# Mixer schedule rebalancing: placement of one weight split, the MoBA output transposes and the router-logit matmuls

A Trainium2 kernel in raw Bass, reviewed for correctness before it was run.

## The reference

~~~python
import jax, jax.numpy as jnp
from jax import lax
import numpy as np
D_MODEL = 1024
BATCH = 1
SEQ = 256
DEPTH = 1
MEM_LEN = 256
EPS = 1e-5
NEG = -1e30
RET_HEADS = 4
RET_DK = 64
RET_DV = 128
RET_CHUNK = 128
MOBA_HEADS = 8
MOBA_HD = 64
MOBA_BLOCK = 256
MOBA_TOPK = 3
MOBA_QCHUNK = 32
MEM_HEADS = 4
MEM_HD = 128
N_BRANCH = 3
N_EXPERTS = 32
TOP_K = 4
D_FF = D_MODEL
SWIGLU_LIMIT = 7.0
SWIGLU_ALPHA = 1.702
MOE_BLOCK = 256
RET_Q = RET_HEADS * RET_DK
RET_V = RET_HEADS * RET_DV
MOBA_W = MOBA_HEADS * MOBA_HD
MEM_W = MEM_HEADS * MEM_HD
IN_SPLITS = (RET_Q, RET_Q, RET_V, RET_V, MOBA_W, MOBA_W, MOBA_W, MEM_W, N_BRANCH * D_MODEL)
D_IN = sum(IN_SPLITS)
SPLIT_POINTS = tuple(int(v) for v in np.cumsum(IN_SPLITS)[:-1])
kernel_name = "hybrid_retention_moba_memory_moe"
def rms_norm(x, g):
    xf = x.astype(jnp.float32)
    y = xf * lax.rsqrt(jnp.mean(xf * xf, axis=-1, keepdims=True) + EPS)
    return (y * g.astype(jnp.float32)).astype(x.dtype)
def retention(q, k, v):
    B, S, H, dk = q.shape
    dv = v.shape[-1]
    C = RET_CHUNK
    nc = S // C
    log_g = jnp.log1p(-jnp.exp2(-5.0 - jnp.arange(H, dtype=jnp.float32)))
    i = jnp.arange(C, dtype=jnp.float32)
    diff = i[:, None] - i[None, :]
    decay_in = jnp.where(diff >= 0, jnp.exp(jnp.maximum(diff, 0.0)[None] * log_g[:, None, None]), 0.0).astype(q.dtype)
    decay_k = jnp.exp((C - 1 - i)[:, None] * log_g[None, :]).astype(q.dtype)
    decay_q = jnp.exp((i + 1)[:, None] * log_g[None, :]).astype(q.dtype)
    decay_chunk = jnp.exp(C * log_g).astype(v.dtype)
    qc = q.reshape(B, nc, C, H, dk)
    kc = k.reshape(B, nc, C, H, dk)
    vc = v.reshape(B, nc, C, H, dv)
    scores = jnp.einsum("bnihd,bnjhd->bnhij", qc, kc) * decay_in
    intra = jnp.einsum("bnhij,bnjhe->bnihe", scores, vc)
    upd = jnp.einsum("bnjhd,bnjhe->nbhde", kc * decay_k[:, :, None], vc)
    def step(state, u):
        return decay_chunk[None, :, None, None] * state + u, state
    _, prev = lax.scan(step, jnp.zeros((B, H, dk, dv), v.dtype), upd)
    cross = jnp.einsum("bnihd,nbhde->bnihe", qc * decay_q[:, :, None], prev)
    return (intra + cross).reshape(B, S, H, dv)
def moba_attention(q, k, v):
    B, H, S, d = q.shape
    BS = MOBA_BLOCK
    QC = MOBA_QCHUNK
    nb = -(-S // BS)
    n_sel = min(MOBA_TOPK, nb)
    pad = ((0, 0), (0, 0), (0, nb * BS - S), (0, 0))
    kb = jnp.pad(k, pad).reshape(B, H, nb, BS, d)
    vb = jnp.pad(v, pad).reshape(B, H, nb, BS, d)
    k_mean = jnp.mean(kb.astype(jnp.float32), axis=3)
    q_blk = jnp.arange(S) // BS
    gate = jnp.einsum("bhsd,bhnd->bhsn", q.astype(jnp.float32), k_mean)
    past = jnp.arange(nb)[None, :] < q_blk[:, None]
    gate = jnp.where(past, gate, -jnp.inf)
    _, idx = lax.top_k(gate, n_sel)
    valid = idx < q_blk[:, None]
    slopes = jnp.exp2(-8.0 * (jnp.arange(H, dtype=jnp.float32) + 1.0) / H)
    scale = d ** -0.5
    nq = S // QC
    q_ch = q.reshape(B, H, nq, QC, d).transpose(2, 0, 1, 3, 4)
    idx_ch = idx.reshape(B, H, nq, QC, n_sel).transpose(2, 0, 1, 3, 4)
    valid_ch = valid.reshape(B, H, nq, QC, n_sel).transpose(2, 0, 1, 3, 4)
    starts = jnp.arange(nq, dtype=jnp.int32) * QC
    bi = jnp.arange(B)[:, None, None, None]
    hi = jnp.arange(H)[None, :, None, None]
    kpos = jnp.arange(BS)
    def chunk(args):
        qc, idc, vld, start = args
        t = start + jnp.arange(QC)
        bid = start // BS
        k_own = lax.dynamic_index_in_dim(kb, bid, axis=2, keepdims=False)
        v_own = lax.dynamic_index_in_dim(vb, bid, axis=2, keepdims=False)
        dist_own = (t[:, None] - (bid * BS + kpos)[None, :]).astype(jnp.float32)
        sc_own = jnp.einsum("bhqd,bhkd->bhqk", qc, k_own).astype(jnp.float32) * scale - slopes[:, None, None] * dist_own
        sc_own = jnp.where(dist_own >= 0, sc_own, NEG)
        k_sel = kb[bi, hi, idc]
        v_sel = vb[bi, hi, idc]
        dist_sel = (t[None, None, :, None, None] - (idc[..., None] * BS + kpos)).astype(jnp.float32)
        sc_sel = jnp.einsum("bhqd,bhqjkd->bhqjk", qc, k_sel).astype(jnp.float32) * scale - slopes[None, :, None, None, None] * dist_sel
        sc_sel = jnp.where(vld[..., None], sc_sel, NEG)
        sc = jnp.concatenate([sc_own, sc_sel.reshape(B, H, QC, n_sel * BS)], axis=-1)
        p = jax.nn.softmax(sc, axis=-1).astype(v.dtype)
        p_own = p[..., :BS]
        p_sel = p[..., BS:].reshape(B, H, QC, n_sel, BS)
        return jnp.einsum("bhqk,bhkd->bhqd", p_own, v_own) + jnp.einsum("bhqjk,bhqjkd->bhqd", p_sel, v_sel)
    out = lax.map(chunk, (q_ch, idx_ch, valid_ch, starts))
    return out.transpose(1, 0, 3, 2, 4).reshape(B, S, H * d)
def hybrid_mixer(x, mem, g_mix, w_in, b_gate, g_ret_out, g_moba_q, g_moba_k, g_mem, w_mem_kv, g_mem_q, g_mem_k, w_br_ret, w_br_moba, w_br_mem, w_out):
    B, S, D = x.shape
    h = rms_norm(x, g_mix)
    rq, rk, rv, rg, mq, mk, mv, cq, gl = jnp.split(h @ w_in, SPLIT_POINTS, axis=-1)
    o_ret = retention(rq.reshape(B, S, RET_HEADS, RET_DK), rk.reshape(B, S, RET_HEADS, RET_DK) * (RET_DK ** -0.5), rv.reshape(B, S, RET_HEADS, RET_DV))
    o_ret = (rms_norm(o_ret, g_ret_out) * jax.nn.silu(rg.reshape(B, S, RET_HEADS, RET_DV))).reshape(B, S, RET_V)
    qm = rms_norm(mq.reshape(B, S, MOBA_HEADS, MOBA_HD), g_moba_q).transpose(0, 2, 1, 3)
    km = rms_norm(mk.reshape(B, S, MOBA_HEADS, MOBA_HD), g_moba_k).transpose(0, 2, 1, 3)
    vm = mv.reshape(B, S, MOBA_HEADS, MOBA_HD).transpose(0, 2, 1, 3)
    o_moba = moba_attention(qm, km, vm)
    M = mem.shape[1]
    mk_, mv_ = jnp.split(rms_norm(mem, g_mem) @ w_mem_kv, 2, axis=-1)
    qc = rms_norm(cq.reshape(B, S, MEM_HEADS, MEM_HD), g_mem_q)
    kc = rms_norm(mk_.reshape(B, M, MEM_HEADS, MEM_HD), g_mem_k)
    vc = mv_.reshape(B, M, MEM_HEADS, MEM_HD)
    sc = jnp.einsum("bshd,bmhd->bhsm", qc, kc).astype(jnp.float32) * (MEM_HD ** -0.5)
    p = jax.nn.softmax(sc, axis=-1).astype(vc.dtype)
    o_mem = jnp.einsum("bhsm,bmhd->bshd", p, vc).reshape(B, S, MEM_W)
    gates = jax.nn.sigmoid((gl + b_gate).astype(jnp.float32)).astype(x.dtype).reshape(B, S, N_BRANCH, D)
    y = gates[:, :, 0] * (o_ret @ w_br_ret) + gates[:, :, 1] * (o_moba @ w_br_moba) + gates[:, :, 2] * (o_mem @ w_br_mem)
    return x + y @ w_out
def moe_ffn(x, g_ffn, w_router, b_router, w_mlp1, b_mlp1, w_mlp2, b_mlp2):
    B, S, D = x.shape
    N = B * S
    xt = rms_norm(x, g_ffn).reshape(N, D)
    logits = (xt @ w_router + b_router).astype(jnp.float32)
    top_v, top_e = lax.top_k(logits, TOP_K)
    wts = jax.nn.softmax(top_v, axis=-1).astype(x.dtype)
    P = N * TOP_K
    T = MOE_BLOCK
    e_flat = top_e.reshape(P)
    tok_flat = jnp.arange(P, dtype=jnp.int32) // TOP_K
    w_flat = wts.reshape(P)
    order = jnp.argsort(e_flat)
    e_sorted = e_flat[order]
    tok_sorted = tok_flat[order]
    w_sorted = w_flat[order]
    counts = jnp.bincount(e_flat, length=N_EXPERTS)
    starts = jnp.cumsum(counts) - counts
    padded = ((counts + T - 1) // T) * T
    pad_ends = jnp.cumsum(padded)
    pad_starts = pad_ends - padded
    dest = pad_starts[e_sorted] + (jnp.arange(P) - starts[e_sorted])
    NB = -(-P // T) + N_EXPERTS
    R = NB * T
    slot_tok = jnp.full((R,), N, dtype=jnp.int32).at[dest].set(tok_sorted)
    slot_w = jnp.zeros((R,), x.dtype).at[dest].set(w_sorted)
    block_e = jnp.minimum(jnp.searchsorted(pad_ends, jnp.arange(NB) * T, side="right"), N_EXPERTS - 1)
    x_pad = jnp.concatenate([xt, jnp.zeros((1, D), xt.dtype)], axis=0)
    xb = x_pad[slot_tok].reshape(NB, T, D)
    def expert_block(args):
        xblk, e = args
        hdn = xblk @ w_mlp1[e] + b_mlp1[e]
        x_glu = jnp.minimum(hdn[:, ::2], SWIGLU_LIMIT)
        x_lin = jnp.clip(hdn[:, 1::2], -SWIGLU_LIMIT, SWIGLU_LIMIT)
        act = x_glu * jax.nn.sigmoid(SWIGLU_ALPHA * x_glu) * (x_lin + 1.0)
        return act @ w_mlp2[e] + b_mlp2[e]
    yb = lax.map(expert_block, (xb, block_e)).reshape(R, D) * slot_w[:, None]
    y = jnp.zeros((N + 1, D), x.dtype).at[slot_tok].add(yb)[:N]
    return x + y.reshape(B, S, D)
def setup_inputs(seed: int = 0) -> dict:
    key = jax.random.key(seed)
    ks = jax.random.split(key, 24)
    f32 = jnp.float32
    def nrm(k, shape, fan_in):
        return jax.random.normal(k, shape, f32) * (fan_in ** -0.5)
    def gain(k, shape):
        return 1.0 + 0.02 * jax.random.normal(k, shape, f32)
    L = DEPTH
    return {
        "x": jax.random.normal(ks[0], (BATCH, SEQ, D_MODEL), f32),
        "mem": jax.random.normal(ks[1], (BATCH, MEM_LEN, D_MODEL), f32),
        "g_mix": gain(ks[2], (L, D_MODEL)),
        "w_in": nrm(ks[3], (L, D_MODEL, D_IN), D_MODEL),
        "b_gate": 0.01 * jax.random.normal(ks[4], (L, N_BRANCH * D_MODEL), f32),
        "g_ret_out": gain(ks[5], (L, RET_DV)),
        "g_moba_q": gain(ks[6], (L, MOBA_HD)),
        "g_moba_k": gain(ks[7], (L, MOBA_HD)),
        "g_mem": gain(ks[8], (L, D_MODEL)),
        "w_mem_kv": nrm(ks[9], (L, D_MODEL, 2 * MEM_W), D_MODEL),
        "g_mem_q": gain(ks[10], (L, MEM_HD)),
        "g_mem_k": gain(ks[11], (L, MEM_HD)),
        "w_br_ret": nrm(ks[12], (L, RET_V, D_MODEL), RET_V),
        "w_br_moba": nrm(ks[13], (L, MOBA_W, D_MODEL), MOBA_W),
        "w_br_mem": nrm(ks[14], (L, MEM_W, D_MODEL), MEM_W),
        "w_out": nrm(ks[15], (L, D_MODEL, D_MODEL), D_MODEL),
        "g_ffn": gain(ks[16], (L, D_MODEL)),
        "w_router": nrm(ks[17], (L, D_MODEL, N_EXPERTS), D_MODEL),
        "b_router": 0.01 * jax.random.normal(ks[18], (L, N_EXPERTS), f32),
        "w_mlp1": nrm(ks[19], (L, N_EXPERTS, D_MODEL, 2 * D_FF), D_MODEL),
        "b_mlp1": 0.01 * jax.random.normal(ks[20], (L, N_EXPERTS, 2 * D_FF), f32),
        "w_mlp2": nrm(ks[21], (L, N_EXPERTS, D_FF, D_MODEL), D_FF),
        "b_mlp2": 0.01 * jax.random.normal(ks[22], (L, N_EXPERTS, D_MODEL), f32),
    }
def reference(x, mem, g_mix, w_in, b_gate, g_ret_out, g_moba_q, g_moba_k, g_mem, w_mem_kv, g_mem_q, g_mem_k, w_br_ret, w_br_moba, w_br_mem, w_out, g_ffn, w_router, b_router, w_mlp1, b_mlp1, w_mlp2, b_mlp2):
    for l in range(DEPTH):
        x = hybrid_mixer(x, mem, g_mix[l], w_in[l], b_gate[l], g_ret_out[l], g_moba_q[l], g_moba_k[l], g_mem[l], w_mem_kv[l], g_mem_q[l], g_mem_k[l], w_br_ret[l], w_br_moba[l], w_br_mem[l], w_out[l])
        x = moe_ffn(x, g_ffn[l], w_router[l], b_router[l], w_mlp1[l], b_mlp1[l], w_mlp2[l], b_mlp2[l])
    return x
_drawn_inputs = setup_inputs
def setup_inputs(seed=0):
    import zlib
    import numpy as np
    out = dict(_drawn_inputs(seed))
    spreads = {}
    factors = {'b_gate': 3.87,
     'g_moba_q': 11.473,
     'g_moba_k': 2.851,
     'g_mem': 4.56,
     'g_mem_q': 2.995,
     'g_mem_k': 2.812,
     'b_mlp1': 21.599,
     'b_mlp2': 24.789,
     'g_ret_out': 5.028,
     'b_router': 3.814,
     'g_ffn': 2.829}
    for name, (base, spread) in spreads.items():
        noise = np.random.default_rng([zlib.crc32(name.encode()), seed]).standard_normal(out[name].shape)
        drawn = base * np.exp(spread * noise) if base else spread * noise
        out[name] = __import__('jax').numpy.asarray(drawn.astype(out[name].dtype))
    for name, factor in factors.items():
        out[name] = (out[name] * factor).astype(out[name].dtype)
    return out
~~~

## The kernel before

This version passed the check below.

Parts that the change does not touch are left out, as marked.

~~~python
import concourse.bass as bass
from concourse import mybir
from contextlib import ExitStack
F32 = mybir.dt.float32
F32R = mybir.dt.float32r
I32 = mybir.dt.int32
U32 = mybir.dt.uint32
ALU = mybir.AluOpType
ACT = mybir.ActivationFunctionType
AX = mybir.AxisListType
P = 128
S = 256
TT = S // P
D = 1024
KC = D // P
EPS = 1e-5
RET_H, RET_DK, RET_DV = 4, 64, 128
MOBA_H, MOBA_HD = 8, 64
MEM_H, MEM_HD = 4, 128
NE = 32
TOPK = 4
FF2 = 2 * D
LIMIT, ALPHA = 7.0, 1.702
SL = 64
MISC = 4 * P + 128
MAX_ITEMS = NE + (S * TOPK) // SL
G_COLS = 512
GROUPS = [("rqk", KC), ("mq", KC), ("mk", KC), ("cq", KC), ("ck", KC), ("cv", KC), ("rv", KC), ("mv", KC), ("rg", KC)]
GROUPS += [(f"gate{i}", KC) for i in range(6)]
BRANCH_ORDER = [(n, br) for n in range(2) for br in ("moba", "ret", "mem")]
GROUPS += [(f"br_{br}{n}", 4) for n, br in BRANCH_ORDER]
GROUPS += [(f"out{n}", KC) for n in range(2)]
GI = {name: i for i, (name, _) in enumerate(GROUPS)}
W_IN_COL = {"rqk": 0, "rv": 512, "rg": 1024, "mq": 1536, "mk": 2048, "mv": 2560, "cq": 3072,
            **{f"gate{i}": 3584 + 512 * i for i in range(6)}}
UNITS = [(g, hk) for g, (_, kc) in enumerate(GROUPS) for hk in range(kc // 4)]
N_MIX = len(UNITS)
UNITS_DONE = [sum(1 for (gg, _) in UNITS if gg <= g) for g in range(len(GROUPS))]
RING = 6
MIX_RING = 4
NATIVE_GROUPS = ("rqk",)
SPLIT_UNITS = [m for m, (g, _) in enumerate(UNITS) if GROUPS[g][0] not in NATIVE_GROUPS]
MIX_HL = 2
SPLIT_3 = SPLIT_UNITS.index(UNITS_DONE[GI["gate5"]])
HI_SLOT = [k % MIX_HL if k < SPLIT_3 else (k - SPLIT_3 + MIX_HL) % (MIX_HL + 1) for k in range(len(SPLIT_UNITS))]
HI_LAST = [max([i for i in range(k) if HI_SLOT[i] == HI_SLOT[k]], default=None) for k in range(len(SPLIT_UNITS))]
assert N_MIX % MIX_RING == 0 and HI_SLOT[SPLIT_3 - 1] == MIX_HL - 1
W1U, W2U = 8, 4
IU = W1U + W2U
NATIVE = {1, 4, 9}
NATIVE_0 = {3, 6}
HL = 3
SPLIT = [u for u in range(IU) if u not in NATIVE]
SPLIT_0 = [u for u in range(W1U) if u not in NATIVE_0]
W2_SPLIT = [u for u in SPLIT if u >= W1U]
W2_NATIVE = [u for u in NATIVE if u >= W1U]
assert len(SPLIT) % HL == 0 and IU % RING == 0 and len(SPLIT_0) == len(SPLIT) - len(W2_SPLIT) and SPLIT_0[:HL] == list(range(HL))
Q_GROUPS = ["rqk", "mq", "mk", "cq", "ck"]
HEADS = [("moba", h) for h in range(MOBA_H)] + [("mem", h) for h in range(MEM_H)]
NH = len(HEADS)
SLOTS = ["mv", "rg"] + [f"gate{i}" for i in range(6)]
def schedule():
    def splits(g, which=(0, 1)):
        units = [m for m in SPLIT_UNITS if UNITS[m][0] == g]
        return [("split", m) for i, m in enumerate(units) if i in which]
    def tasks(*keys):
        return [("task",) + key for key in keys]
    tiles = range(TT)
    between = {"rqk": tasks(*[("hT", 1, t, kk) for t in tiles for kk in range(2)]),
               "mq": tasks(*[("qT", "rqk", t) for t in tiles]),
               "mk": tasks(*[("qT", "mq", t) for t in tiles], ("ret_s", 0), ("ret_s", 1)),
               "cq": tasks(*[("qT", "mk", t) for t in tiles]),
               "ck": tasks(*[("qT", "cq", t) for t in tiles]),
               "cv": tasks(*[("qT", "ck", t) for t in tiles]),
               "rv": tasks(("ret_o", 0), ("ret_s", 2), ("ret_s", 3))}
    steps = tasks(*[("hT", 0, t, kk) for t in tiles for kk in range(2)])
    for g in ("rqk", "mq", "mk", "cq", "ck", "cv", "rv"):
        steps += splits(GI[g] + 1) + [("group", g)] + between[g]
    for s, g in enumerate(SLOTS):
        last = g == SLOTS[-1]
        steps += splits(GI[g] + 1) + splits(GI[g] + 2) if last else splits(GI[g] + 1, (0,))
        steps += [("group", g)]
        if g == "mv":
            steps += tasks(("ret_o", 1))
        steps += tasks(*[("pv", a) for a in (2 * s - 4, 2 * s - 3) if 0 <= a < NH])
        steps += tasks(*[("pT", a) for a in (2 * s - 2, 2 * s - 1) if 0 <= a < NH])
        if not last:
            steps += splits(GI[g] + 1, (1,))
        steps += tasks(*[("sc", a) for a in (2 * s, 2 * s + 1) if a < NH])
        if g == "gate4":
            steps += tasks(*[("oT", "moba", t) for t in tiles])
        if g == "gate5":
            steps += tasks(*[("oT", "ret", t) for t in tiles])
    rest = SPLIT_UNITS[SPLIT_3 + 2:]
    for i, (n, br) in enumerate(BRANCH_ORDER):
        steps += [("split", rest.pop(0)), ("group", f"br_{br}{n}")]
        if i == 0:
            steps += tasks(*[("oT", "mem", t) for t in tiles])
        if i == 4:
            steps += tasks(*[("yT", 0, t) for t in tiles])
    steps += [("split", rest.pop(0)), ("group", "out0")] + tasks(*[("yT", 1, t) for t in tiles])
    steps += [("split", rest.pop(0)), ("half", "out0")]
    steps += [("group", "out1")] + tasks(*[("xT", t, 0) for t in tiles])
    steps += [("half", "out1")] + tasks(*[("xT", t, 1) for t in tiles]) + tasks(("pos",))
    assert not rest and sorted(s[1] for s in steps if s[0] == "split") == SPLIT_UNITS
    return steps
LATE = [("cnt",), ("off",), ("tabT",), ("tab",)] + [("b2", t, n) for t in range(TT) for n in range(2)]
END = IU
LATE_PE = {(0, 2): [("tab",)], (0, END): LATE[4:6], (1, 0): [LATE[6]], (1, 1): [LATE[7]]}
LATE_DVE = {(0, 4): [("tab",)], (0, END): LATE[4:6], (1, 0): [LATE[6]], (1, 2): [LATE[7]]}
NORMS = ["x", "mem", "mq", "mk", "cq", "ck", "ret0", "ret1", "x2"]
SQUARES = [2, 2, 1, 1, 1, 1, 1, 1, 4]
SUMS = [0, 0, 1, 1, 1, 1, 1, 1, 1]
ROUTE = ["lg0", "lg1", "max0", "max1", "mi0", "mi1", "nv", "if", "oh0", "oh1", "m0", "m1", "rse", "w4", "ow0", "ow1", "g0", "g1",
         "posm", "g3", "n", "off", "offr", "s1", "s2", "s3", "t1", "t2", "u1", "u2", "u3", "si", "sz",
         "posi", "gi", "bsel", "it"]
PARTS = [s[1:] for s in schedule() if s[0] == "task" and (s[1] in ("oT", "yT"))]
RI = {n: i + 1 for i, n in enumerate(ROUTE)}
STEPS = schedule()
TASKS = {s[1:]: n for n, s in enumerate([s for s in STEPS if s[0] == "task"])}
N_TASKS = len(TASKS)
def host_constants():
    import numpy as np
    i = np.arange(P, dtype=np.float64)[:, None]
    t = np.arange(S, dtype=np.float64)[None, :]
    diff = t - i
    decay = np.zeros((P, RET_H, 384))
    for h in range(RET_H):
        lg = np.log1p(-np.exp2(-5.0 - h))
        d = np.where(diff >= 0, np.exp(np.maximum(diff, 0) * lg), 0.0) * RET_DK ** -0.5
        decay[:, h, 0:S] = d
        decay[:, h, S:384] = d[:, 0:P]
    alibi = np.zeros((P, TT, S))
    for tt in range(TT):
        dist = (i + P * tt) - t
        alibi[:, tt, :] = np.where(dist >= 0, -dist, -1e33)
# ... lines 137 to 149 left out
def build(nc, a, out):
    ctx = ExitStack()
    with ctx:
        def sem(name):
            return ctx.enter_context(nc.semaphore(name))
        def sb(name, shape, dt=F32, scope=ctx):
            return scope.enter_context(nc.sbuf_tensor(name, shape, dt))
# ... lines 157 to 161 left out
        X = sb("X", [P, TT, D])
        first = ExitStack()
        hTh = sb("hTh", [P, KC, S], F32R, scope=first)
        first.close()
        hT = sb("hT", [P, KC, S])
        first = ExitStack()
        mTl = sb("mTl", [P, KC, S], F32R, scope=first)
        first.close()
        hx = sb("hx", [P, TT, D])
        first = ExitStack()
        mTh = sb("mTh", [P, KC, S], F32R, scope=first)
        first.close()
        mT = sb("mT", [P, KC, S])
        misc = sb("misc", [P, MISC])
        ident, before, ones, slotn = (misc[:, i * P:(i + 1) * P] for i in range(4))
# ... lines 177 to 181 left out
        gffn = sb("gffn", [P, D])
        wr = sb("wr", [P, KC, NE])
        brt = sb("brt", [P, NE])
        gains = sb("gains", [P, 3 * KC + 5])
        gcol = gains[:, 0:2 * KC]
        fcol = gains[:, 2 * KC:3 * KC]
        qgain = gains[:, 3 * KC:]
        stat = sb("stat", [P, 3, 16 * len(NORMS)])
        smx = sb("smx", [P, 4, 2 * NH])
# ... lines 191 to 200 left out
        MG = sb("MG", [P, TT, NE])
# ... lines 202 to 204 left out
        PG = sb("PG", [P, 2, TT, MAX_ITEMS])
# ... lines 206 to 213 left out
        mix = ExitStack()
        oTp = {br: [sb(f"oT_{br}{p}", [P, 4, S], F32R, scope=mix) for p in range(2)] for br in ("moba", "ret", "mem")}
        mem = sb("mem", [P, TT, D], scope=mix)
        V = {g: sb(f"V_{g}", [P, TT, 512], scope=mix) for g in ("rv", "cv", "mv", "rg")}
# ... lines 218 to 220 left out
        PT = [PTs[:, i * 512:(i + 1) * 512] for i in range(4)]
        o = {br: sb(f"o_{br}", [P, TT, 512], scope=mix) for br in ("ret", "mem", "moba")}
        alibi = sb("alibi", [P, TT * S], scope=mix)
        hTl = sb("hTl", [P, KC, S], F32R, scope=mix)
        mix.close()
        probs = [hx[:, i // 2, (i % 2) * 512:(i % 2) * 512 + 512] for i in range(4)]
# ... lines 227 to 229 left out
        rgs = mem[:, 1, :].rearrange("p (t n) -> p t n", t=TT)
        tmp = V["rv"]
        hTf = PTs[:, :].rearrange("p (k s) -> p k s", s=S)
        y = hx
        b2s = o["moba"][0:NE, :, :].rearrange("p t n -> p (t n)")
        b1raw = PTs[0:64, :]
        raw += [sb(f"raw{i}", [P, 2048]) for i in range(MIX_RING, RING)]
        hi = [sb("hi", [P, 2048], F32R)] + mix_hi
        lo = [sb(f"lo{i}", [P, 2048], F32R) for i in range(HL)]
        XG = sb("XG", [P, KC, 2 * SL], F32R)
        AT = sb("AT", [P, KC, 2, SL], F32R)
        YH = sb("YH", [P, D], F32R)
        YL = sb("YL", [P, D], F32R)
# ... lines 243 to 245 left out
        SG = sb("SG", [P, TT, 2 * SL], F32R)
        SS = sb("SS", [P, TT, 2 * SL], F32R)
        ST = sb("ST", [P, S], F32R)
        SS2 = sb("SS2", [P, TT, 2 * SL], F32R)
        STL = sb("STL", [P, 2 * S], F32R)
        BL = sb("BL", [P, 2 * SL], F32R)
        slotw = sb("slotw", [P, 1])
        YH2, YL2 = xth[:, 0, :], xtl[:, 0, :]
        HB = mT[:, 0:4, :].rearrange("p k s -> p (k s)")
        HS = mT[:, 4:8, :].rearrange("p k s -> p (k s)")
        hview = hT[:, :, :].rearrange("p k s -> p (k s)")
        glu, lin, sig, act_t = (hview[:, i * 512:(i + 1) * 512] for i in range(4))
        PS = ctx.enter_context(nc.psum_tensor("PS", [P, 4096], F32))
        banks = [PS[:, i * 512:(i + 1) * 512] for i in range(8)]
        pair = [PS[:, i * 1024:(i + 1) * 1024].rearrange("p (t n) -> p t n", t=TT) for i in range(2)]
        def bank(key):
            return banks[4 + TASKS[key] % 4]
        raw_in = [sem(f"raw_in{i}") for i in range(RING)]
        x_half = [sem(f"x_half{t}") for t in range(TT)]
        mem_in, const_in, table_in, bcast_in, b1_in, b2_in = (sem(n) for n in ("mem_in", "const_in", "table_in", "bcast_in", "b1_in", "b2_in"))
        unit_used = sem("unit_used")
        task_done = sem("task_done")
# ... lines 268 to 277 left out
        y_done = sem("y_done")
        x2_done = sem("x2_done")
        silu_done = sem("silu_done")
        xt_done = sem("xt_done")
        row0_done, logits_done = sem("row0_done"), sem("logits_done")
        late_done = sem("late_done")
        late_read = [sem(f"late_read{i}") for i in range(2)]
# ... lines 285 to 308 left out
        N_CONST, N_TABLE, N_BCAST = 2, 2, 3
        def sigmoid_gate(act, i):
            act.wait_ge(pair_sem(f"gate{i}"), GI[f"gate{i}"] // 2 + 1)
            act.activation(gates[:, :, 512 * i:512 * i + 512], gates[:, :, 512 * i:512 * i + 512], ACT.Sigmoid).then_inc(sig_done, 1)
        def raw_at(j, u):
            if isinstance(j, int) and j == 0:
                slot, uses = (MIX_RING + u) % RING, u // RING + 1
            else:
# ... lines 317 to 320 left out
        def split_count(j, u):
            if isinstance(j, int) and j == 0:
                return sum(1 for x in SPLIT_0 if x <= u)
            return j * len(SPLIT) + (sum(1 for x in SPLIT if x <= u) - len(W2_SPLIT))
        def native_count(j, u):
            if isinstance(j, int) and j == 0:
                return sum(1 for x in NATIVE_0 if x <= u)
            return j * len(NATIVE) + (sum(1 for x in NATIVE if x <= u) - len(W2_NATIVE))
# ... lines 329 to 334 left out
        def unit_done(eng, j, u):
            if native(j, u):
                eng.wait_ge(nat_used, native_count(j, u))
            else:
                eng.wait_ge(hl_used, split_count(j, u))
        def in_sbuf(eng, key):
            n = TASKS[key]
            eng.wait_ge(bank_read[n % 4], n // 4 + 1)
# ... lines 343 to 356 left out
        def _(sp):
# ... lines 358 to 377 left out
            def slot_free(j, u):
                if isinstance(j, int) and j == 0 and u < RING:
                    slot, _ = raw_at(j, u)
                    sp.wait_ge(unit_used, N_MIX - MIX_RING + slot + 1 if slot < MIX_RING else UNITS_DONE[GI["out0"] - 1])
                    return
                if isinstance(j, int) and j == 1 and u < RING:
# ... lines 384 to 423 left out
        def _(pool):
            def load_router(pool):
                pool.dma_start(gffn[:, :], a["g_ffn"][0:1, :].to_broadcast([P, D])).then_inc(bcast_in, 16)
                pool.dma_start(brt[:, :], a["b_router"][0:1, :].to_broadcast([P, NE])).then_inc(bcast_in, 16)
                pool.dma_start(wr[:, :, :], a["w_router"][0].rearrange("(k p) e -> p k e", p=P)).then_inc(bcast_in, 16)
            pool.wait_ge(unit_used, 4)
            for i in range(6):
                if i == 2:
                    load_router(pool)
                if i >= 2:
                    pool.wait_ge(pair_sem(f"gate{i - 2}"), GI[f"gate{i - 2}"] // 2 + 1)
                pool.dma_start(bg[:, i % 2, :], a["b_gate"][0:1, 512 * i:512 * i + 512].to_broadcast([P, 512])).then_inc(bias_in[i % 2], 16)
            pool.wait_ge(pair_sem("gate5"), GI["gate5"] // 2 + 1)
            for t in range(TT):
                pool.wait_ge(task_done, TASKS[("oT", "moba", t)] + 1)
            pool.dma_start(b2s, a["b_mlp2"][0]).then_inc(b2_in, 16)
            pool.dma_start(bsel[:, 0:NE], a["misc"][0:64, 4 * P + 64:4 * P + 64 + NE]).then_inc(b2_in, 16)
# ... lines 441 to 452 left out
        def _(act):
# ... lines 454 to 502 left out
            for step in STEPS:
# ... lines 504 to 507 left out
                elif step[0] == "group":
# ... lines 509 to 516 left out
                    if g in ("mq", "mk", "cq", "ck"):
                        act.wait_ge(unit_used, UNITS_DONE[GI[g]])
                        act.wait_ge(sq_done, sum(SQUARES[:NORMS.index(g)]))
                        act.activation(sq.rearrange("p (t n) -> p t n", t=TT), P2, ACT.Square).then_inc(sq_done, 1)
                        heads = TT * (MOBA_H if g[0] == "m" else MEM_H)
                        roots(g, heads, MOBA_HD if g[0] == "m" else MEM_HD)
                    elif g in V:
                        act.wait_ge(unit_used, UNITS_DONE[GI[g]])
                        act.activation(V[g][:, :, :], P2, ACT.Copy).then_inc(pair_sem(g), 1)
                    elif g == "gate3":
                        act.wait_ge(pair_sem("rg"), GI["rg"] // 2 + 1)
                        act.activation(rgs, V["rg"][:, :, :], ACT.Sigmoid).then_inc(sig_done, 1)
                        for i in range(4):
# ... lines 530 to 600 left out
                for n, t in {("half", "out0"): [(0, 0), (0, 1)], ("group", "out1"): [(1, 0)], ("half", "out1"): [(1, 1)]}.get(step, []):
                    act.wait_ge(x2_done, TT * n + t + 1)
                    act.wait_ge(sq_done, sum(SQUARES[:-1]) + TT * n + t)
                    act.activation(y[:, t, 512 * n:512 * n + 512], X[:, t, 512 * n:512 * n + 512], ACT.Square,
# ... lines 605 to 664 left out
        def _(dve):
# ... lines 666 to 692 left out
            for step in STEPS:
# ... lines 694 to 696 left out
                if step[0] in ("group", "half"):
# ... lines 698 to 707 left out
                    if g == "rqk":
                        dve.wait_ge(unit_used, UNITS_DONE[GI[g]])
                        dve.tensor_copy(tq[0][:, :, :], P2).then_inc(free, 1)
                    elif g in ("mq", "mk", "cq", "ck"):
# ... lines 712 to 724 left out
                    elif g.startswith("gate"):
                        i = int(g[-1])
                        dve.wait_ge(bias_in[i % 2], 16 * (i // 2 + 1))
                        dve.wait_ge(unit_used, UNITS_DONE[GI[g]])
                        for t in range(TT):
                            ins = dve.tensor_tensor(gates[:, t, 512 * i:512 * i + 512], P2[:, t, :], bg[:, i % 2, :], ALU.add)
# ... lines 731 to 736 left out
                    elif g.startswith("br_"):
# ... lines 738 to 740 left out
                        half = slice(512 * n, 512 * n + 512)
                        dve.wait_ge(unit_used, UNITS_DONE[GI[g]])
                        dve.wait_ge(sig_done, gate + 2)
                        if br == BRANCH_ORDER[0][1]:
                            dve.tensor_tensor(y[:, :, half], P2, gates[:, :, col:col + 512], ALU.mult).then_inc(free, 1)
                        else:
                            linked(dve.tensor_tensor(tmp[:, :, :], P2, gates[:, :, col:col + 512], ALU.mult), free, GI[g] // 2 + 1)
                            k = 2 * n + (br == BRANCH_ORDER[-1][1]) + 1
                            if k % 2:
                                first = f"br_{BRANCH_ORDER[0][1]}{n}"
                                dve.wait_ge(pair_sem(first), GI[first] // 2 + 1)
                            linked(dve.tensor_tensor(y[:, :, half], y[:, :, half], tmp[:, :, :], ALU.add), y_done, k)
                    elif g.startswith("out"):
# ... lines 754 to 756 left out
                        for t in rows:
                            if n == 1 and t == 0:
                                dve.wait_ge(row0_done, 1)
                            else:
                                dve.wait_ge(unit_used, UNITS_DONE[GI[g]])
                            dve.tensor_tensor(X[:, t, half], X[:, t, half], P2[:, t, :], ALU.add).then_inc(x2_done, 1)
                        if step == ("half", "out0"):
                            dve.wait_ge(b1h, 1)
# ... lines 765 to 810 left out
                elif kind == "sc":
# ... lines 812 to 826 left out
                    dve.wait_ge(exp_done, 2 * h + 2)
                    dve.reciprocal(smx[:, 3, cols], smx[:, 2, cols]).then_inc(rcp_done if moba else done, 1)
                elif kind == "pv":
                    h = key[1]
# ... lines 831 to 870 left out
                elif kind == "pos":
                    r = stat[:, 2, 16 * NORMS.index("x2"):]
                    for t in range(TT):
                        dve.wait_ge(logits_done, t + 1)
                        dve.scalar_tensor_tensor(lg[:, t, :], pair[GI["out0"] % 2][:, t, 0:NE], r[:, t:t + 1], brt[:, :],
                                                 ALU.mult, ALU.add).then_inc(rout, 1)
# ... lines 877 to 973 left out
            def body(j):
                later = not isinstance(j, int)
                for u in range(W1U):
                    if later or j or u >= HL:
                        low(j, u)
                    if u == 0 and (later or j >= 1):
                        activations_low(j)
                    for key in [] if later else LATE_DVE.get((j, u), []):
                        late_task(key)
                    if u == 1 and later:
                        output_low(j - 2)
                        dve.wait_ge(st_pe, j)
                        scatter_matrix(j - 2)
                    if later and u in (5, 7):
                        for q in ((0, 1) if u == 5 else (2, 3)):
                            add(j - 2, q)
# ... lines 990 to 1045 left out
        def _(pe):
            unit = 0
            for step in STEPS:
                if step[0] == "split":
                    continue
                if step[0] in ("group", "half"):
                    g = step[1]
                    gi_, kc = GI[g], dict(GROUPS)[g]
                    if g == "rqk":
                        for t in range(TT):
                            for kk in range(2):
                                in_sbuf(pe, ("hT", 0, t, kk))
                    if g == "mq":
                        pe.wait_ge(hTl_done, 1)
                    if g == "ck":
                        pe.wait_ge(hTl_done, 2)
                    if g.startswith("br_"):
                        for t in range(TT):
                            in_sbuf(pe, ("oT", g[3:-1], t))
                    if g == "out0":
                        for t in range(TT):
                            in_sbuf(pe, ("yT", int(step[0] == "half"), t))
                    if gi_ >= 2 and step[0] == "group":
                        pe.wait_ge(pair_free[gi_ % 2], gi_ // 2)
                    src = hTf
                    parts = oTp[g[3:-1]] if g.startswith("br_") else (mTh, mTl) if g in ("ck", "cv") else (hTh, hTl)
                    units = list(range(kc // 4))
                    order = [(t, hk) for hk in units for t in range(TT)]
                    if g == "out0":
                        order = [(t, int(step[0] == "half")) for t in range(TT)]
                    if g == "out1":
                        order = [(int(step[0] == "half"), hk) for hk in units]
                    for t, hk in order:
                        m = unit + hk
                        w = raw[m % MIX_RING][:, :].rearrange("p (k n) -> p k n", k=4)
                        if t == 0 and g in NATIVE_GROUPS:
                            pe.wait_ge(raw_in[m % MIX_RING], 16 * (m // MIX_RING + 1))
                        elif t == 0:
                            pe.wait_ge(wl_done, SPLIT_UNITS.index(m) + 1)
                        for kk in range(4):
                            k = 4 * hk + kk
                            rows = slice(t * P, (t + 1) * P)
                            if g in NATIVE_GROUPS:
                                mm = pe.matmul(pair[gi_ % 2][:, t, :], src[:, k, rows], w[:, kk, :], start=(k == 0), stop=(k == kc - 1))
                            else:
                                wh = mix_high_part(m)[:, :].rearrange("p (k n) -> p k n", k=4)[:, kk, :]
                                wl = rest[m % MIX_RING][:, :].rearrange("p (k n) -> p k n", k=4)[:, kk, :]
                                pe.matmul(pair[gi_ % 2][:, t, :], parts[0][:, k, rows], wh, start=(k == 0), stop=False)
                                pe.matmul(pair[gi_ % 2][:, t, :], parts[0][:, k, rows], wl, start=False, stop=False)
                                mm = pe.matmul(pair[gi_ % 2][:, t, :], parts[1][:, k, rows], wh, start=False, stop=(k == kc - 1))
                        if t == 1:
                            mm.then_inc(unit_used, 1)
                        elif g == "out1" and hk == units[-1]:
                            mm.then_inc(row0_done, 1)
                    if step[0] == "half" or g not in ("out0", "out1"):
                        unit += kc // 4
                    continue
# ... lines 1103 to 1115 left out
                elif kind == "qT":
                    g, t = key[1:]
                    pe.wait_ge(pair_sem(g), GI[g] // 2 + 1)
                    mm = transposes(lambda c: tq[Q_GROUPS.index(g) % 2][:, t, c * P:(c + 1) * P])
                elif kind == "ret_s":
# ... lines 1121 to 1123 left out
                    for t in range(TT):
                        in_sbuf(pe, ("qT", "rqk", t))
                    pe.matmul(b[:, 0:S], k[:, 0:P], q, start=True, stop=True)
                    mm = pe.matmul(b[:, S:384], k[:, P:S], q[:, P:S], start=True, stop=True)
                elif kind == "ret_o":
                    hp = key[1]
                    pe.wait_ge(pair_sem("rv"), GI["rv"] // 2 + 1)
                    for hh in range(2):
                        h = 2 * hp + hh
                        in_sbuf(pe, ("ret_s", h))
                        v = V["rv"][:, :, h * RET_DV:(h + 1) * RET_DV]
                        sc = retS[h % 2]
                        pe.matmul(b[:, hh * P:(hh + 1) * P], sc[:, 0:P], v[:, 0, :], start=True, stop=True)
# ... lines 1137 to 1139 left out
                elif kind == "sc":
                    br, h = HEADS[key[1]]
                    gq, gk = ("mq", "mk") if br == "moba" else ("cq", "ck")
                    for t in range(TT):
                        in_sbuf(pe, ("qT", gq, t))
                        in_sbuf(pe, ("qT", gk, t))
                    rows, c = (slice(64 * (h % 2), 64 * (h % 2) + 64), h // 2) if br == "moba" else (slice(0, P), h)
                    for it in range(TT):
                        mm = pe.matmul(b[:, it * S:(it + 1) * S], qTs[gq][rows, c, it * P:(it + 1) * P], qTs[gk][rows, c, :],
                                       start=True, stop=True)
                elif kind == "pT":
                    h = key[1]
                    pe.wait_ge(exp_done, 2 * h + 2)
                    order = [(0, 0), (1, 0), (1, 1)] if HEADS[h][0] == "moba" else [(0, 0), (0, 1), (1, 0), (1, 1)]
                    mm = transposes(lambda c: probs[h % 4][:, order[c][0] * S + order[c][1] * P:order[c][0] * S + (order[c][1] + 1) * P],
                                    blocks=len(order))
                elif kind == "pv":
                    h = key[1]
                    br, hh = HEADS[h]
                    hd, vg = (MOBA_HD, "mv") if br == "moba" else (MEM_HD, "cv")
                    in_sbuf(pe, ("pT", h))
                    pe.wait_ge(pair_sem(vg), GI[vg] // 2 + 1)
                    order = [(0, 0), (1, 0), (1, 1)] if br == "moba" else [(0, 0), (0, 1), (1, 0), (1, 1)]
                    for c, (it, jt) in enumerate(order):
                        last = c + 1 == len(order) or order[c + 1][0] != it
                        mm = pe.matmul(b[:, it * hd:(it + 1) * hd], PT[h % 4][:, c * P:(c + 1) * P], V[vg][:, jt, hh * hd:(hh + 1) * hd],
                                       start=(jt == 0), stop=last)
                elif kind == "oT":
                    br, t = key[1:]
                    if br == "ret":
                        pe.wait_ge(silu_done, 2)
                    else:
                        for h in range(NH):
                            if HEADS[h][0] == br:
                                in_sbuf(pe, ("pv", h))
                    mm = transposes(lambda c: o[br][:, t, c * P:(c + 1) * P])
                elif kind == "yT":
                    nn, t = key[1:]
                    pe.wait_ge(y_done, 2 * nn + 2)
                    mm = transposes(lambda c: y[:, t, nn * 512 + c * P:nn * 512 + (c + 1) * P])
                elif kind == "xT":
                    t, kk = key[1:]
                    pe.wait_ge(x2_done, TT * kk + t + 1)
                    mm = transposes(lambda c: X[:, t, (4 * kk + c) * P:(4 * kk + c + 1) * P])
                elif kind == "pos":
                    pe.wait_ge(rout, RI["m1"])
                    pe.matmul(b[:, 0:NE], before, MG[:, 0, :], start=True, stop=True)
                    pe.matmul(b[:, NE:2 * NE], ones, MG[:, 0, :], start=True, stop=False)
                    mm = pe.matmul(b[:, NE:2 * NE], before, MG[:, 1, :], start=False, stop=True)
                mm.then_inc(task_done, 1)
                if kind == "xT" and key[1] == TT - 1:
                    for t in range(TT):
                        in_sbuf(pe, ("xT", t, kk))
                        if kk == 0 and t == 0:
                            pe.wait_ge(bcast_in, 16 * N_BCAST)
                            pe.wait_ge(x2_done, TT)
                        for k in range(4 * kk, 4 * kk + 4):
                            lm = pe.matmul(pair[GI["out0"] % 2][:, t, 0:NE], mT[:, k, t * P:(t + 1) * P], wr[:, k, :],
                                           start=(k == 0), stop=(k == KC - 1))
                        if kk == 1:
                            lm.then_inc(logits_done, 1)
            def late_task(key):
                kind, b, n = key[0], late_bank(key), LATE.index(key)
                if n >= 2:
                    pe.wait_ge(late_read[n % 2], n // 2)
                if kind == "cnt":
                    for t in range(TT):
                        mm = pe.matmul(b[0:NE, 0:1], MG[:, t, :], ones[:, 0:1], start=(t == 0), stop=(t == 1))
                elif kind == "tabT":
                    pe.wait_ge(rout, RI["posm"])
                    for t in range(TT):
                        pe.transpose(b[0:NE, t * P:(t + 1) * P], posm[:, t, :], ident)
                        mm = pe.transpose(b[0:NE, S + t * P:S + (t + 1) * P], G[:, t, :], ident)
                elif kind == "off":
                    pe.wait_ge(rout, RI["n"])
                    pe.matmul(b[0:NE, 0:1], before[0:NE, 0:NE], rt[:, 4:5], start=True, stop=True)
                    mm = pe.matmul(b[0:1, 2:3], ones[0:NE, 0:1], rt[:, 4:5], start=True, stop=True)
                elif kind == "tab":
                    pe.wait_ge(rout, RI["sz"])
                    late_in_sbuf(pe, ("tabT",))
                    m = MAX_ITEMS - NE
                    for t in range(TT):
                        rows = slice(t * P, (t + 1) * P)
                        pe.matmul(b[:, t * m:(t + 1) * m], tabT[:, 0, rows], selw[:, 0, NE:], start=True, stop=False)
                        pe.matmul(b[:, t * m:(t + 1) * m], ones[0:NE, :], selw[:, 1, NE:], start=False, stop=True)
                        pe.matmul(b[:, (2 + t) * m:(3 + t) * m], tabT[:, 1, rows], selw[:, 0, NE:], start=True, stop=True)
                    pe.matmul(b[0:64, 4 * m:5 * m], twice, selw[:, 0, NE:], start=True, stop=True)
                    mm = pe.matmul(b[0:1, 5 * m:6 * m], iotap[0:NE, :], selw[:, 0, NE:], start=True, stop=True)
                elif kind == "b2":
                    t, nn = key[1:]
                    pe.wait_ge(b2_in, 32)
                    mm = pe.matmul(b, tabT[:, 1, t * P:(t + 1) * P], b2s[:, nn * 512:nn * 512 + 512], start=True, stop=True)
                mm.then_inc(late_done, 1)
            def gather(i):
                pe.wait_ge(sg_done, 3 * (i + 1))
                for part, xt in enumerate((xth, xtl)):
                    if part and isinstance(i, int) and i == 0:
                        pe.wait_ge(xl_done, TT)
                    for k in range(KC):
                        for t in range(TT):
                            mm = pe.matmul(banks[6 + part][:, k * SL:(k + 1) * SL], xt[:, t, k * P:(k + 1) * P], SG[:, t, 0:SL],
                                           start=(t == 0), stop=(t == 1))
                    mm.then_inc(ga_pe, 1)
            def products(j, u, first, chunks, lhs, width, out0, last_chunk, use_native):
                slot, uses = raw_at(j, u)
                if use_native:
# ... lines 1246 to 1251 left out
                for c in range(chunks):
                    for p, w in enumerate(parts):
                        for n in range(width // 512):
                            mm = pe.matmul(PS[:, out0 + n * 512:out0 + (n + 1) * 512],
                                           lhs(c).bitcast(F32) if use_native else lhs(c),
                                           w[:, c * width + n * 512:c * width + (n + 1) * 512],
                                           start=(first and c == 0 and p == 0),
                                           stop=(last_chunk and c == chunks - 1 and p == len(parts) - 1))
                mm.then_inc(nat_used if use_native else hl_used, 1)
            def up(j, u):
                products(j, u, False, 1, lambda c: XG[:, u, :], FF2, 0, u == W1U - 1, native(j, u))
            def down(j, u, v, out0=2048):
                products(j, u, v == 0, 2, lambda c: AT[:, 2 * v + c, :, :].rearrange("p a s -> p (a s)"), D, out0, v == W2U - 1,
                         native(j, u))
            def scatter_transposes(i):
# ... lines 1267 to 1275 left out
            def body(j):
# ... lines 1277 to 1283 left out
                for u in range(W1U):
# ... lines 1285 to 1287 left out
                    if u == 2:
# ... lines 1289 to 1293 left out
                        mm.then_inc(st_pe, 1)
                    if later and u == 4:
                        pe.wait_ge(atl, j)
                        pe.wait_ge(yh, j - 1)
# ... lines 1298 to 1301 left out
                        scatter(j - 2, 1)
                    if later and u == 6:
                        for q in (2, 3):
                            pe.wait_ge(sc_add, 4 * (j - 2) + (q - 1))
# ... lines 1306 to 1370 left out
NAMES = ["x", "mem", "g_mix", "w_in", "b_gate", "g_ret_out", "g_moba_q", "g_moba_k", "g_mem", "w_mem_kv", "g_mem_q", "g_mem_k",
         "w_br_ret", "w_br_moba", "w_br_mem", "w_out", "g_ffn", "w_router", "b_router", "w_mlp1", "b_mlp1", "w_mlp2", "b_mlp2"]
def kernel(x, mem, g_mix, w_in, b_gate, g_ret_out, g_moba_q, g_moba_k, g_mem, w_mem_kv, g_mem_q, g_mem_k, w_br_ret, w_br_moba,
# ... lines 1374 to 1379 left out
    arrays = {n: np.ascontiguousarray(v) for n, v in given.items()}
    cols = [arrays[n][0].reshape(KC, P).T for n in ("g_mix", "g_mem", "g_ffn")]
    cols += [np.tile(arrays[n][0], P // arrays[n].shape[1])[:, None] for n in ("g_moba_q", "g_moba_k", "g_mem_q", "g_mem_k", "g_ret_out")]
    arrays["gains"] = np.ascontiguousarray(np.concatenate(cols, 1))
# ... lines 1384 to 1387 left out
    aps = {n: nc.dram_tensor(f"in_{n}", v.shape, mybir.dt.from_np(v.dtype), kind="ExternalInput").ap() for n, v in arrays.items()}
    out = nc.dram_tensor("out", (1, S, D), F32, kind="ExternalOutput").ap()
# ... lines 1390 to 1393 left out
~~~

## The change

The change evens out the instruction streams of the mixer phase. The second weight split for `mv` moves behind the `rv` group and its retention tasks, and the MoBA output transposes move ahead of the memory-head work in the `gate4` slot, so that ready work goes first. On the tensor engine, the router-logit matmuls that ran in two halves around the last output projection now run as one block after the final transpose of the residual. The arithmetic and its order of accumulation are meant to stay the same.

~~~diff
--- before.py
+++ after.py
@@ -74,22 +74,25 @@
                "cv": tasks(*[("qT", "ck", t) for t in tiles]),
                "rv": tasks(("ret_o", 0), ("ret_s", 2), ("ret_s", 3))}
     steps = tasks(*[("hT", 0, t, kk) for t in tiles for kk in range(2)])
     for g in ("rqk", "mq", "mk", "cq", "ck", "cv", "rv"):
-        steps += splits(GI[g] + 1) + [("group", g)] + between[g]
+        if g == "rv":
+            steps += splits(GI[g] + 1, (0,)) + [("group", g)] + between[g] + splits(GI[g] + 1, (1,))
+        else:
+            steps += splits(GI[g] + 1) + [("group", g)] + between[g]
     for s, g in enumerate(SLOTS):
         last = g == SLOTS[-1]
         steps += splits(GI[g] + 1) + splits(GI[g] + 2) if last else splits(GI[g] + 1, (0,))
         steps += [("group", g)]
         if g == "mv":
             steps += tasks(("ret_o", 1))
+        if g == "gate4":
+            steps += tasks(*[("oT", "moba", t) for t in tiles])
         steps += tasks(*[("pv", a) for a in (2 * s - 4, 2 * s - 3) if 0 <= a < NH])
         steps += tasks(*[("pT", a) for a in (2 * s - 2, 2 * s - 1) if 0 <= a < NH])
         if not last:
             steps += splits(GI[g] + 1, (1,))
         steps += tasks(*[("sc", a) for a in (2 * s, 2 * s + 1) if a < NH])
-        if g == "gate4":
-            steps += tasks(*[("oT", "moba", t) for t in tiles])
         if g == "gate5":
             steps += tasks(*[("oT", "ret", t) for t in tiles])
     rest = SPLIT_UNITS[SPLIT_3 + 2:]
     for i, (n, br) in enumerate(BRANCH_ORDER):
@@ -1186,19 +1189,20 @@
                     pe.matmul(b[:, 0:NE], before, MG[:, 0, :], start=True, stop=True)
                     pe.matmul(b[:, NE:2 * NE], ones, MG[:, 0, :], start=True, stop=False)
                     mm = pe.matmul(b[:, NE:2 * NE], before, MG[:, 1, :], start=False, stop=True)
                 mm.then_inc(task_done, 1)
-                if kind == "xT" and key[1] == TT - 1:
-                    for t in range(TT):
-                        in_sbuf(pe, ("xT", t, kk))
-                        if kk == 0 and t == 0:
-                            pe.wait_ge(bcast_in, 16 * N_BCAST)
-                            pe.wait_ge(x2_done, TT)
-                        for k in range(4 * kk, 4 * kk + 4):
-                            lm = pe.matmul(pair[GI["out0"] % 2][:, t, 0:NE], mT[:, k, t * P:(t + 1) * P], wr[:, k, :],
-                                           start=(k == 0), stop=(k == KC - 1))
-                        if kk == 1:
-                            lm.then_inc(logits_done, 1)
+                if key == ("xT", TT - 1, 1):
+                    for kk in range(2):
+                        for t in range(TT):
+                            in_sbuf(pe, ("xT", t, kk))
+                            if kk == 0 and t == 0:
+                                pe.wait_ge(bcast_in, 16 * N_BCAST)
+                                pe.wait_ge(x2_done, TT)
+                            for k in range(4 * kk, 4 * kk + 4):
+                                lm = pe.matmul(pair[GI["out0"] % 2][:, t, 0:NE], mT[:, k, t * P:(t + 1) * P], wr[:, k, :],
+                                               start=(k == 0), stop=(k == KC - 1))
+                            if kk == 1:
+                                lm.then_inc(logits_done, 1)
             def late_task(key):
                 kind, b, n = key[0], late_bank(key), LATE.index(key)
                 if n >= 2:
                     pe.wait_ge(late_read[n % 2], n // 2)
~~~

## The check

The check is the build for the chip, then a run in the instruction-level simulator with its race detector on. The run must end, and the outputs must be finite and agree with the reference within bounds. The ways it can end:

A. it passes
B. a data race: two accesses to the same memory (SBUF, PSUM or DRAM) that nothing orders, a PSUM bank conflict among them
C. a semaphore race: a wait that different increments can meet, or an increment or clear that is not ordered with a wait and can change what the wait sees
D. deadlock or hang: instructions wait on each other for ever, whether the build finds the cycle, the simulator stops, or the run times out
E. NaN or inf turns up in an output or on the way
F. wrong values: finite, but they differ from the reference by more than the check allows
G. a read of memory that was never written or still holds another tile's data, or an access out of bounds
H. the build refuses the kernel: no space, an operand or instruction that the hardware rules do not allow, or a check of the builder such as low-precision accumulation
I. the chip stops the program with an error

## The review, before the run

**Split order.** Units are `rqk` 0–1, `mq` 2–3, up to `rv` 12–13, `mv` 14–15 and `rg` 16–17.
- Emission order stays 14, 15, 16, so `pe.wait_ge(wl_done, SPLIT_UNITS.index(m) + 1)` still counts correctly. The `sorted(...) == SPLIT_UNITS` assert holds.
- Unit 15 is k=13: `HI_SLOT` 1, `HI_LAST` k=11, which is unit 13. That unit is consumed by PE's `rv` group, which needs only splits 12 and 13.
- The tasks now ahead of split 15 are `ret_o 0`, `ret_s 2` and `ret_s 3`. In the code shown they need `pair_sem("rv")`, `qT` and `ret_s` results, and never `mv` weights.
- Next comes split 16, which waits for PE to use unit 14. The order `for hk in units for t` finishes unit 14 before unit 15 is needed. There is no cycle, and the later slots already follow this pattern.
- Ordering lost: ACT and DVE no longer pass split 15 before the `rv` step. ACT's eviction keeps its own `act.wait_ge(unit_used, UNITS_DONE[GI[g]])`. The retention results come from PE tasks issued after the `rv` group.

**MoBA transposes.** Counting tasks, `pv 6` and `pv 7` are 48 and 49, and `sc 10` and `sc 11` are 52 and 53.
- `oT moba` moves from 58, 59 to 54, 55. `pv 8`, `pv 9` become 56, 57, and `pT 10`, `pT 11` become 58, 59. From 60 on nothing is renumbered.
- Heads 0–7 are all MoBA, and their last `pv` is 49, so `o["moba"]` is complete. PE enforces this with `in_sbuf(pe, ("pv", h))`: `bank_read[0]` and `bank_read[1]` at 13.
- Bank predecessors become 54 after 50, 55 after 51, 56 after `sc 10` and 57 after `sc 11`. These evictions belong to the `gate3` steps, earlier in every stream, so no engine waits on its own future.
- `PARTS` keeps its order: moba, ret, mem, yT.
- The `b2s` load over `o["moba"]` derives its wait from `TASKS[("oT", "moba", t)] + 1`. It also waits for `pair_sem("gate5")`, so the lower count opens no hole.

**Logits block.** `key == ("xT", TT - 1, 1)` matches the tuple `("xT", 1, 1)` exactly once. The inner `kk` shadows a value that is no longer needed.
- `xT` tasks are 70, 71, 72 and 73, in four different banks. Waits are `bank_read[2]` and `[3]` at 18, then `[0]` and `[1]` at 19. All evictions precede `pos` (74) in the step order, so each wait can be met.
- Accumulation is unchanged: per t, k runs 0..7 with `start` at 0 and `stop` at 7. The t=0 and t=1 regions are in PSUM banks 2 and 3, so neither start clears the other's written bits.
- `out0` is group 21, which is pair 1. `out1` is group 22, which is pair 0. No group writes pair 1 in between.
- DVE's last read of `out0` is covered by `x2_done`: PE has already waited for 4 at `xT (1,1)`, above the `TT` asked for here.
- `logits_done` still gets two increments, one per t, and DVE waits for `t + 1`. DVE reads bank 2 while PE writes bank 3, so there is no collision.
- `wr` is guarded by `bcast_in` at 48. `mT` is guarded by `in_sbuf`.
- Dropping PE's `bcast_in` and `xT` waits before `("half", "out1")` matters if something relied on `unit_used` or `task_done` to imply them. That half reads split weights and `parts`, and neither is written by `xT` evictions.
- Later reuse of banks 0–3 by `up` follows `pos`, where PE waits `rout` at `RI["m1"]`. That count is past both `lg` reads.

**Shapes and numerics.** No operand, dtype or summation order changes. There are no new allocations.

**Least trusted place.** The hidden ACT and DVE branches for `split` and `oT`, and the memory behind the third high-part slot. An ordering taken only from the old position would be lost there. At `gate4`, though, the move only reorders `oT moba` against `pv 8/9`, `pT 10/11` and the second split for `gate5`, and apart from reads of `ident` these share no SBUF operand in the code shown.

Chances: A 93%, B 2.5%, C 0.5%, D 2%, E 0.3%, F 1%, G 0.4%, H 0.2%, I 0.1%.
Forecast: A

## The result

The version passed the check.

## Which parts matter

Each of these was run through the same check:

- the change without its part at lines 78 to 78 (from `steps += splits(GI[g] + 1) + [("group", g)] + between[g]`) of the kernel before: passed the check
- the change without its part at lines 1190 to 1200 (from `if kind == "xT" and key[1] == TT - 1:`) of the kernel before: passed the check

## Why

**What the runs decide.** The full change passed. It also passed without its part at line 78 (the `rv` split) and without its part at lines 1190 to 1200 (the logits block). Neither of those parts is needed by the others. Both of those runs kept the `oT moba` move. That move alone, and the change without it, are not run. The reasons below are read from the code; the passes agree with them.

**Logits block.** `key == ("xT", TT - 1, 1)` is true for one task, number 73.
- The block waits for `xT` tasks 70 to 73: `bank_read[2]` and `[3]` at 18, then `[0]` and `[1]` at 19. PE has issued all four by then.
- It still precedes `pos` (74) in PE's order. That matters because PE's `pos` waits with `pe.wait_ge(rout, RI["m1"])`, a count of 12, while DVE's first step there is `dve.wait_ge(logits_done, t + 1)`.
- A slip that keeps the old test `key[1] == TT - 1` around the new double loop would also match task 71. PE would then wait for the eviction of task 72, which PE issues only later, after `("half", "out1")`. That is a hang (not run).
- Placing the block behind `pos` would hang too: PE would wait in `pos` for `rout`, and DVE for logits that PE has yet to issue (not run).

**Accumulation.** With kk outside t, both row blocks' groups are open at once. `start=(k == 0)` comes once per t.
- `out0` is group 21, so its pair is 1, and t=0 and t=1 lie in banks 2 and 3.
- The Trainium skill, "PSUM — Partial Sum Buffer", says that a starting matmul clears the written bits of its own bank only, on the quadrants it writes. With both regions in one bank, the start for t=1 would make t=0 lose its first four products (not run).
- Between the last `out0` product and the logits no group uses pair 1: `out1` is group 22, pair 0.
- DVE's adds out of `out0` are finished, since the `xT` branch waits for `x2_done` at `TT * kk + t + 1`. That is 4 here, above the `TT` that the block asks for.

**MoBA transposes.** `oT moba` goes from tasks 58, 59 to 54, 55, and `pv 8`, `pv 9`, `pT 10`, `pT 11` move up by two. From 60 on the numbers are unchanged.
- Banks and wait counts follow, because both come from the table: `banks[4 + TASKS[key] % 4]` and `eng.wait_ge(bank_read[n % 4], n // 4 + 1)`.
- The inputs are ready: the last MoBA `pv` is task 49, in the `gate3` slot, and PE waits for it with `in_sbuf(pe, ("pv", h))`.
- One slot earlier, ahead of `pv 6` and `pv 7`, PE would wait for tasks it had not issued and hang (not run).
- The load of `b2s` over `o["moba"]` uses `TASKS[("oT", "moba", t)] + 1`, so its threshold moves along, and `pair_sem("gate5")` stands in front of it.

**Weight split.** The emission order 14, 15, 16 is kept, so `SPLIT_UNITS.index(m) + 1` still names the right count.
- Unit 15 takes high slot 1 after unit 13, which belongs to `rv`.
- Formerly the split stood before the `rv` step. The `rv` eviction does not lean on that: it has `act.wait_ge(unit_used, UNITS_DONE[GI[g]])`, which is 14.
- Moving split 15 behind split 16 would have broken the count behind `wl_done` (not run).

**Not settled.** The split branches and most of the eviction branches of ACT and DVE are not printed, so the waits in those are inferred from the shown tables and the passes. No run shows whether the reordering saves time.

## On a chip

A run on a chip is not shown, nor is any gain in time. After the first `logits_done`, DVE may read bank 2 while PE still writes bank 3; the Trainium skill, "PSUM — Partial Sum Buffer", reports that accesses by two engines to different banks ran clean on trn2, so this overlap itself should hold. The rest is judged from the code alone.

## The review in hindsight

The forecast was right. What decided it was recounting the tasks: `oT moba` at 54 and 55, `xT` at 70 to 73, `pos` at 74, and then checking the `bank_read` thresholds of the moved waits against the order in which PE issues. That showed that none of those PE waits points at a task issued later. The step that placed the two logit regions in banks 2 and 3 confirmed something the change leaves as it was: the two accumulation groups are interleaved in the same order in the version before.

One claim stood firmer than its support. On `("half", "out1")` the review says of the split weights and `parts` that "neither is written by `xT` evictions", although the eviction code is not printed. The shown logit matmuls read `mT`, which makes `mT` the likely target. The allocations show `hT` over `hTh` and `mT` over `mTh`, so a write to `mT` would miss `hTh`. Writing out that aliasing would have grounded the claim for `hTh`; `hTl` and the split weights need the same look. The pass agrees with it.

The review put its doubt on the hidden ACT and DVE branches, which was fair. The run without the `rv` part also passed, so nothing else in the change depended on the new place of that split.

## What to carry to other kernels

When steps of a shared schedule move, recount the task numbers and check that every bank, semaphore threshold and DMA guard is derived from the same table. Then check for each in-order engine that no wait names work which that engine issues later.
When matmuls of two accumulation groups are interleaved, look up the bank of each: a starting matmul clears the written bits of its whole bank on the quadrants it writes.
When a step leaves its old place, ask which later access got its ordering only from there, and find that access's own wait.
